# A change to a kernel

A Trainium2 kernel in Tile. Each change is traced through the code before it is run; then its result is given, and at the end why.

## The inputs

From the reference program:

~~~python
D_MODEL = 1024
BATCH = 1
SEQ = 2048
DEPTH = 1
MIX_WIDTH = D_MODEL
SB_WIDTH = D_MODEL // 2
SB_HEADS = 8
SB_HEAD_DIM = SB_WIDTH // SB_HEADS
POOL_WIDTH = MIX_WIDTH - SB_WIDTH
POOL_WINDOWS = (2, 4, 8, 16)
POOL_GROUPS = len(POOL_WINDOWS)
POOL_GROUP_DIM = POOL_WIDTH // POOL_GROUPS
IN_WIDTH = 3 * SB_WIDTH + POOL_WIDTH
D_FF = -(-8 * D_MODEL // (3 * 256)) * 256
Q_BLOCK = 128
N_MOD = 6
EPS = 1e-6
kernel_name = "hybrid_stickbreak_pool_block"
_drawn_inputs = setup_inputs
def setup_inputs(seed: int = 0) -> dict:
    key = jax.random.key(seed)
    ks = jax.random.split(key, 16)
    f32 = jnp.float32
    def nrm(k, shape, fan_in):
        return jax.random.normal(k, shape, f32) * fan_in ** -0.5
    def gain(k):
        return 1.0 + 0.05 * jax.random.normal(k, (DEPTH, D_MODEL), f32)
    return {
        "x": jax.random.normal(ks[0], (BATCH, SEQ, D_MODEL), f32),
        "c": jax.random.normal(ks[1], (BATCH, D_MODEL), f32),
        "w_cond": nrm(ks[2], (DEPTH, D_MODEL, N_MOD * D_MODEL), D_MODEL),
        "b_cond": 0.01 * jax.random.normal(ks[3], (DEPTH, N_MOD * D_MODEL), f32),
        "g_mix_pre": gain(ks[4]),
        "g_mix_post": gain(ks[5]),
        "w_in": nrm(ks[6], (DEPTH, D_MODEL, IN_WIDTH), D_MODEL),
        "w_pool": nrm(ks[7], (DEPTH, POOL_GROUPS, POOL_GROUP_DIM, POOL_GROUP_DIM), POOL_GROUP_DIM),
        "pool_scale": 1.0 + 0.1 * jax.random.normal(ks[8], (DEPTH, POOL_WIDTH), f32),
        "w_out": nrm(ks[9], (DEPTH, MIX_WIDTH, D_MODEL), MIX_WIDTH),
        "g_ffn_pre": gain(ks[10]),
        "g_ffn_post": gain(ks[11]),
        "w_gate": nrm(ks[12], (DEPTH, D_MODEL, D_FF), D_MODEL),
        "w_up": nrm(ks[13], (DEPTH, D_MODEL, D_FF), D_MODEL),
        "w_down": nrm(ks[14], (DEPTH, D_FF, D_MODEL), D_FF),
    }
def setup_inputs(seed=0):
    import zlib
    import numpy as np
    out = dict(_drawn_inputs(seed))
    spreads = {}
    factors = {'b_cond': 3.724}
    for name, (base, spread) in spreads.items():
        noise = np.random.default_rng([zlib.crc32(name.encode()), seed]).standard_normal(out[name].shape)
        drawn = base * np.exp(spread * noise) if base else spread * noise
        out[name] = __import__('jax').numpy.asarray(drawn.astype(out[name].dtype))
    for name, factor in factors.items():
        out[name] = (out[name] * factor).astype(out[name].dtype)
    return out
~~~

## The kernel

This version passes the check below.

~~~python
from contextlib import ExitStack
import concourse.bass as bass
import concourse.tile as tile
from concourse import mybir
from concourse.masks import make_identity
from concourse._compat import with_exitstack
F32 = mybir.dt.float32
F32R = mybir.dt.float32r
AF = mybir.ActivationFunctionType
ALU = mybir.AluOpType
ET = mybir.EngineType
PSUM = bass.MemoryType.PSUM
DRAM = bass.MemoryType.DRAM
P = 128
S = 2048
D = 1024
KC = D // P
HEADS = 8
DH = 64
SBW = 512
NG = 4
DFF = 2816
NF = DFF // P
TB = 512
NTB = S // TB
NT = S // P
EPS = 1e-6
NEG = -1e30
WT = 4
LAG = 2
OFF = 7
@with_exitstack
def block_kernel(ctx, tc, x, c, w_cond, b_cond, g_mix_pre, g_mix_post, w_in, w_pool,
                 pool_scale, w_out, g_ffn_pre, g_ffn_post, w_gate, w_up, w_down, out):
    nc = tc.nc
    CS, WS, WOS = nc.gpsimd, nc.gpsimd, 4
    xf = x[0]
    of = out[0]
    w_cond, w_in, w_out = w_cond[0], w_in[0], w_out[0]
    w_gate, w_up, w_down = w_gate[0], w_up[0], w_down[0]
    w_pool = w_pool[0]
    def raw(ap):
        return ap.bitcast(F32)
    def split(hi, lo, src, low=nc.vector):
        nc.scalar.copy(hi, src)
        low.tensor_tensor(lo, src, raw(hi), ALU.subtract)
    def rows(w):
        return w.rearrange("(kc p) n -> p kc n", p=P)
    def mm3(ps, terms, first=True, last=True):
        n = len(terms)
        for i, ((lh, ll), (rh, rl)) in enumerate(terms):
            nc.tensor.matmul(ps, lh, rh, start=first and i == 0, stop=False)
            nc.tensor.matmul(ps, lh, rl, start=False, stop=False)
            nc.tensor.matmul(ps, ll, rh, start=False, stop=last and i == n - 1)
    def open_pool(stack, name, bufs=1, side=None):
        kw = {"side": side} if side else {}
        return stack.enter_context(tc.tile_pool(name=name, bufs=bufs, reuse_waits="tile", **kw))
    dram = ctx.enter_context(tc.tile_pool(name="dram", bufs=1, space=DRAM))
    const = ctx.enter_context(tc.tile_pool(name="const", bufs=1))
    def dt(name, shape):
        return dram.tile(shape, F32, tag=name, name=name)
    qd = [[dt(f"qd{i}_{tb}", [2, P, TB]) for tb in range(NTB)] for i in range(4)]
    kd = [[dt(f"kd{i}_{tb}", [2, P, TB]) for tb in range(NTB)] for i in range(4)]
    vd = [dt(f"vd{i}", [TB, HEADS, P]) for i in range(NTB)]
    mtd = [dt(f"mtd{i}", [KC, P, TB]) for i in range(NTB)]
    x1d = [dt(f"x1d{i}", [P, D]) for i in range(NT)]
    h2d = [dt(f"h2d{i}", [P, KC, P]) for i in range(NT // 2)]
    f0d = [dt(f"f0d{i}", [P, TB]) for i in range(NT // 2)]
    gmd = dt("gmd", [P, D])
    gfd = dt("gfd", [P, D])
    ident = const.tile([P, P], F32, tag="ident", name="ident")
    make_identity(nc, ident)
    mhalf = const.tile([P, 1], F32, tag="mhalf", name="mhalf")
    nc.vector.memset(mhalf, -0.5)
    mods = {n: const.tile([P, KC], F32, tag=n, name=n) for n in ("am", "bm", "af", "bf")}
    def rstd_of(pool, ss, name):
        v = pool.tile([P, 1], F32, tag="rs_v", bufs=2, name=f"{name}_v")
        nc.vector.tensor_scalar(v, ss, 1.0 / D, EPS, ALU.mult, ALU.add)
        r = pool.tile([P, 1], F32, tag="rs_r", bufs=2, name=f"{name}_r")
        nc.gpsimd.tensor_tensor(r, v, mhalf, ALU.pow)
        return r
    def modulated_t(pool, new_ps, xs, a, b, name):
        for half in range(2):
            pt = new_ps(f"{name}_pt{half}")
            for j in range(4):
                kc = 4 * half + j
                nc.tensor.transpose(pt[:, j * P:(j + 1) * P], xs[:, kc * P:(kc + 1) * P], ident)
            h32 = pool.tile([P, 4, P], F32, tag="h32", bufs=2, name=f"{name}_h{half}")
            for j in range(4):
                kc = 4 * half + j
                if half:
                    nc.scalar.activation(h32[:, j, :], pt[:, j * P:(j + 1) * P], AF.Identity,
                                         bias=b[:, kc:kc + 1], scale=a[:, kc:kc + 1])
                else:
                    nc.vector.tensor_scalar(h32[:, j, :], pt[:, j * P:(j + 1) * P],
                                            a[:, kc:kc + 1], b[:, kc:kc + 1], ALU.mult, ALU.add)
            yield slice(4 * half, 4 * half + 4), h32
    ph1 = ExitStack()
    order = ExitStack()
    order.enter_context(tc.manual_schedule(engines={ET.PE, ET.Activation, ET.DVE, ET.Pool}))
    psp = ph1.enter_context(tc.tile_pool(name="ps1", bufs=2, space=PSUM, reuse_waits="tile"))
    c1 = open_pool(ph1, "c1")
    wst = open_pool(ph1, "wst", bufs=2)
    up = open_pool(ph1, "up")
    def psum(tag, bufs, name):
        return psp.tile([P, TB], F32, tag=tag, bufs=bufs, name=name)
    mm_ps = lambda name: psum("mm", 2, name)
    z_ps = lambda name: psum("z", 2, name)
    t_ps = lambda name: psum("wt", 2, name)
    av_ps = lambda name: psum("av", 2, name)
    ident_r = c1.tile([P, P], F32R, tag="ident_r", name="ident_r")
    nc.vector.tensor_copy(ident_r, ident)
    ones = c1.tile([P, P], F32, tag="ones", name="ones")
    nc.vector.memset(ones, 1.0)
    neg32 = c1.tile([P, P], F32, tag="neg32", name="neg32")
    nc.gpsimd.memset(neg32, 0.0)
    nc.gpsimd.affine_select(out=neg32, in_=neg32, compare_op=ALU.is_gt, fill=NEG, base=0,
                            pattern=[[-1, P]], channel_multiplier=1)
    neg_r = c1.tile([P, P], F32R, tag="neg_r", name="neg_r")
    nc.vector.tensor_copy(neg_r, neg32)
    rcnt = c1.tile([P, 16], F32, tag="rcnt", name="rcnt")
    for j in range(16):
        nc.gpsimd.memset(rcnt[:, j:j + 1], 1.0 / (j + 1))
    colv = c1.tile([P, 68], F32, tag="colv", name="colv")
    cs = c1.tile([P, KC], F32, tag="cs", name="cs")
    wp = [(c1.tile([P, P], F32R, tag=f"wph{g}", name=f"wph{g}"),
           c1.tile([P, P], F32R, tag=f"wpl{g}", name=f"wpl{g}")) for g in range(NG)]
    halo = [c1.tile([P, 16], F32, tag=f"halo{g}", name=f"halo{g}") for g in range(NG)]
    hts = ExitStack()
    ha = open_pool(hts, "ha", side="right")
    hb = open_pool(hts, "hb", side="right")
    pro = ExitStack()
    hc = open_pool(pro, "hc", side="right")
    tokp = open_pool(pro, "tok", bufs=2, side="right")
    condst = ExitStack()
    cond = open_pool(condst, "cond", bufs=2, side="right")
    ht = {}
    c_sb = cond.tile([P, KC], F32, tag="c", bufs=1, name="c_sb")
    nc.sync.dma_start(c_sb, c[0].rearrange("(p kc) -> p kc", p=P))
    vrows = cond.tile([P, P], F32, tag="vrows", bufs=1, name="vrows")
    nc.sync.dma_start(vrows[0:48, :], b_cond[0].rearrange("(r q) -> r q", q=P))
    nc.sync.dma_start(vrows[48:56, :], g_mix_pre[0].rearrange("(r q) -> r q", q=P))
    nc.sync.dma_start(vrows[56:64, :], g_ffn_pre[0].rearrange("(r q) -> r q", q=P))
    nc.sync.dma_start(vrows[64:68, :], pool_scale[0].rearrange("(r q) -> r q", q=P))
    nc.scalar.activation(cs, c_sb, AF.Sigmoid)
    nc.vector.tensor_tensor(cs, cs, c_sb, ALU.mult)
    tv = t_ps("tv")
    nc.tensor.transpose(tv[:, 0:68], vrows[0:68, :], ident[0:68, 0:68])
    nc.vector.tensor_copy(colv, tv[:, 0:68])
    wc_rows = w_cond.rearrange("(p kc) n -> p kc n", p=P)
    def cond_step(acc, part, kc):
        wc = cond.tile([P, D], F32, tag="wc", bufs=4, name=f"wc{part}_{kc}")
        nc.sync.dma_start(wc, wc_rows[:, kc, part * D:(part + 1) * D])
        if kc == 0:
            nc.vector.tensor_scalar_mul(acc, wc, cs[:, 0:1])
        elif part > 1 and kc % 2:
            nc.scalar.mul(wc, wc, cs[:, kc:kc + 1])
            nc.gpsimd.tensor_tensor(acc, acc, wc, ALU.add)
        else:
            nc.vector.scalar_tensor_tensor(acc, wc, cs[:, kc:kc + 1], acc, ALU.mult, ALU.add)
    def new_acc(part):
        return cond.tile([P, D], F32, tag="acc", bufs=2, name=f"acc{part}")
    def column_part(acc, part, dst):
        ps = t_ps(f"cp{part}")
        for kc in range(KC):
            nc.tensor.matmul(ps[:, kc:kc + 1], acc[:, kc * P:(kc + 1) * P], ones[:, 0:1],
                             start=True, stop=True)
        nc.vector.tensor_tensor(dst, ps[:, 0:KC], colv[:, part * KC:(part + 1) * KC], ALU.add)
    def scale_part(acc, part, dst, g0):
        column_part(acc, part, dst)
        nc.vector.scalar_tensor_tensor(dst, dst, 1.0, colv[:, g0:g0 + KC], ALU.add, ALU.mult)
    def gate_part(acc, part, g_post, dst):
        g = cond.tile([1, D], F32, tag="grow", bufs=1, name=f"gr{part}")
        nc.sync.dma_start(g, g_post)
        b = cond.tile([1, D], F32, tag="brow", bufs=1, name=f"br{part}")
        nc.sync.dma_start(b, b_cond[:, part * D:(part + 1) * D])
        o = cond.tile([P, D], F32, tag="wc", bufs=4, name=f"go{part}")
        for half in range(2):
            cols = slice(half * TB, (half + 1) * TB)
            ps = z_ps(f"gp{part}_{half}")
            nc.tensor.matmul(ps, ones, acc[:, cols], start=True, stop=False)
            nc.tensor.matmul(ps, ones[0:1, :], b[0:1, cols], start=False, stop=True)
            pg = z_ps(f"gg{part}_{half}")
            nc.tensor.matmul(pg, ones[0:1, :], g[0:1, cols], start=True, stop=True)
            nc.scalar.copy(o[:, cols], ps)
            nc.vector.tensor_tensor(o[:, cols], o[:, cols], pg, ALU.mult)
        nc.sync.dma_start(dst, o)
    def rest_of_cond():
        for part in (2, 3, 4, 5):
            acc = new_acc(part)
            for kc in range(KC):
                yield lambda: cond_step(acc, part, kc)
            if part == 2:
                yield lambda: gate_part(acc, part, g_mix_post, gmd)
            elif part == 3:
                yield lambda: column_part(acc, part, mods["bf"])
            elif part == 4:
                yield lambda: scale_part(acc, part, mods["af"], 56)
            else:
                yield lambda: gate_part(acc, part, g_ffn_post, gfd)
    def normed_rows(tb, j, xs=None):
        t0 = tb * TB + j * P
        xt = tokp.tile([P, D], F32, tag="xt", name=f"xt{tb}_{j}")
        nc.sync.dma_start(xt, xf[t0:t0 + P, :])
        if xs is None:
            xs = tokp.tile([P, D], F32, tag="xs", name=f"xs{tb}_{j}")
        ss = tokp.tile([P, 1], F32, tag="ss", name=f"ss{tb}_{j}")
        nc.scalar.activation(xs, xt, AF.Square, accum_out=ss)
        r = rstd_of(tokp, ss, f"x{tb}_{j}")
        nc.vector.tensor_scalar_mul(xs, xt, r)
        return xs
    def new_tokens(tb):
        pool = {0: ha, 1: hc, 2: hb, 3: ha}[tb]
        ht[tb] = (pool.tile([P, KC, TB], F32R, tag="hi", name=f"hth{tb}"),
                  pool.tile([P, KC, TB], F32R, tag="lo", name=f"htl{tb}"))
    def put_tokens(tb, j, xs):
        hi, lo = ht[tb]
        cols = slice(j * P, (j + 1) * P)
        for kcs, h32 in modulated_t(tokp, t_ps, xs, mods["am"], mods["bm"], f"x{tb}_{j}"):
            split(hi[:, kcs, cols], lo[:, kcs, cols], h32, nc.gpsimd if kcs.start == 0 else nc.vector)
            yield
    def token_ops(tb, normed=None):
        new_tokens(tb)
        for j in range(4):
            if normed is None:
                xs = normed_rows(tb, j)
                yield
            else:
                xs = normed[j]
            yield from put_tokens(tb, j, xs)
    def store_qk(tb, ps, dst, name):
        eh = wst.tile([P, TB], F32R, tag="eh", bufs=1, name=f"{name}_{tb}h")
        el = wst.tile([P, TB], F32R, tag="el", bufs=1, name=f"{name}_{tb}l")
        split(eh, el, ps)
        nc.sync.dma_start(dst[tb][0], raw(eh))
        nc.sync.dma_start(dst[tb][1], raw(el))
    def pool_ops(tb, ps, g):
        win = 2 << g
        u = up.tile([P, 16 + TB], F32, tag="u", name=f"u{g}_{tb}")
        def take():
            nc.scalar.copy(u[:, 16:], ps)
            nc.gpsimd.tensor_copy(u[:, 0:16], halo[g])
            nc.gpsimd.tensor_copy(halo[g], u[:, TB:TB + 16])
        yield take
        prev, step, ahead, n = u, 1, 1, 0
        while step < win:
            cur = up.tile([P, 16 + TB], F32, tag=f"us{n % 2}", name=f"us{g}_{tb}_{step}")
            yield lambda: nc.vector.tensor_tensor(cur[:, ahead:], prev[:, ahead:],
                                                  prev[:, ahead - step:16 + TB - step], ALU.add)
            prev, step, ahead, n = cur, 2 * step, ahead + 2 * step, n + 1
        m = up.tile([P, TB], F32, tag="um", name=f"um{g}_{tb}")
        def mean():
            nc.vector.scalar_tensor_tensor(m, prev[:, 16:], 1.0 / win, u[:, 16:], ALU.mult, ALU.subtract)
            if tb == 0:
                first = up.tile([P, 16], F32, tag="uf", name=f"uf{g}")
                nc.vector.tensor_tensor(first[:, 0:win], prev[:, 16:16 + win], rcnt[:, 0:win], ALU.mult)
                nc.vector.tensor_tensor(m[:, 0:win], first[:, 0:win], u[:, 16:16 + win], ALU.subtract)
        yield mean
        mh = up.tile([P, TB], F32R, tag="umh", name=f"umh{g}_{tb}")
        ml = up.tile([P, TB], F32R, tag="uml", name=f"uml{g}_{tb}")
        yield lambda: split(mh, ml, m)
        def finish():
            py = mm_ps(f"y{g}_{tb}")
            mm3(py, [(wp[g], (mh, ml))])
            y = up.tile([P, TB], F32, tag="um", name=f"uy{g}_{tb}")
            nc.vector.tensor_scalar_mul(y, py, colv[:, 64 + g:65 + g])
            nc.sync.dma_start(mtd[tb][4 + g], y)
        yield finish
    small = []
    def run_small():
        if small:
            op = next(small[0], None)
            if op is None:
                small.pop(0)
                run_small()
            else:
                op()
    base = {"q": 0, "k": SBW, "u": 3 * SBW}
    def chunk_load(chunk, th):
        kind, m = chunk
        nm = f"w{kind}{m}_{th}"
        w32 = wst.tile([P, KC, P], F32, tag="w32", name=f"{nm}_32")
        n0 = base[kind] + m * P
        nc.sync.dma_start(w32, rows(w_in)[:, :, n0:n0 + P])
        return (w32, wst.tile([P, KC, P], F32R, tag="wh", name=f"{nm}_h"),
                wst.tile([P, KC, P], F32R, tag="wl", name=f"{nm}_l"))
    def chunk_split(c, part):
        ks = slice(2 * part, 2 * part + 2)
        split(c[1][:, ks, :], c[2][:, ks, :], c[0][:, ks, :], nc.gpsimd)
    def pieces(th, chunks, tasks, loaded):
        loaded = dict(enumerate(loaded))
        for i, (n, tb) in enumerate(tasks):
            kind, m = chunks[n]
            hi, lo = ht[tb]
            nxt = tasks[i + 1][0] if i + 1 < len(tasks) else n
            if nxt != n and nxt not in loaded:
                loaded[nxt] = chunk_load(chunks[nxt], th)
                coming = loaded[nxt]
            else:
                coming = None
            w = loaded[n]
            ps = mm_ps(f"{kind}{m}_{tb}")
            for k in range(KC):
                mm3(ps, [((w[1][:, k, :], w[2][:, k, :]), (hi[:, k, :], lo[:, k, :]))],
                    first=k == 0, last=k == KC - 1)
                if coming and k % 2 == 0:
                    chunk_split(coming, k // 2)
                if k == KC - 1:
                    if kind == "u":
                        small.append(pool_ops(tb, ps, m))
                    else:
                        small.append(iter([lambda a=(tb, ps, (qd if kind == "q" else kd)[m], f"{kind}{m}"): store_qk(*a)]))
                run_small()
                yield
    def v_pieces(wvs, pool):
        for tb in range(NTB):
            hi, lo = ht[tb]
            for j in range(4):
                ps = mm_ps(f"v{tb}_{j}")
                cols = slice(j * P, (j + 1) * P)
                for k in range(KC):
                    mm3(ps, [((hi[:, k, cols], lo[:, k, cols]), (wvs[0][:, k, :], wvs[1][:, k, :]))],
                        first=k == 0, last=k == KC - 1)
                    if k == KC - 1:
                        small.append(iter([lambda a=(tb, j, ps, pool): store_v(*a)]))
                    run_small()
                    yield
    def store_v(tb, j, ps, pool):
        ve = pool.tile([P, HEADS, 2, DH], F32R, tag="ve", name=f"ve{tb}_{j}")
        split(ve[:, :, 0, :], ve[:, :, 1, :], ps.rearrange("p (h d) -> p h d", d=DH))
        nc.sync.dma_start(vd[tb][j * P:(j + 1) * P], raw(ve.rearrange("p h l d -> p h (l d)")))
    def drain_small():
        while small:
            run_small()
    def weave(main, sides):
        for n, _ in enumerate(main):
            for ops, first, every in sides:
                if n >= first and (n - first) % every == 0:
                    next(ops, None)
        for ops, _, _ in sides:
            for _ in ops:
                pass
    def rest_of_cond_ops():
        for op in rest_of_cond():
            op()
            yield
    chunks = [("u", g) for g in range(NG)] + [(kind, hp) for hp in range(4) for kind in "qk"]
    early = [hb.tile([P, 4, D], F32, tag=tag, name=f"early_{tag}") for tag in ("hi", "lo")]
    for g in range(NG):
        nc.gpsimd.memset(halo[g], 0.0)
    new_tokens(0)
    ready = [normed_rows(0, j, early[0][:, j, :]) for j in range(4)]
    loaded = [chunk_load(chunks[0], 0)]
    acc0, acc1 = new_acc(0), new_acc(1)
    for kc in range(KC):
        cond_step(acc0, 0, kc)
        if kc % 2:
            chunk_split(loaded[0], kc // 2)
    column_part(acc0, 0, mods["bm"])
    for kc in range(KC):
        cond_step(acc1, 1, kc)
    scale_part(acc1, 1, mods["am"], 48)
    loaded.append(chunk_load(chunks[1], 0))
    ready1 = []
    for j in range(4):
        for _ in put_tokens(0, j, ready[j]):
            pass
        chunk_split(loaded[1], j)
        ready1.append(normed_rows(1, j, early[1][:, j, :]))
    for g in range(NG):
        w32 = cond.tile([P, P], F32, tag="wp32", name=f"wp32_{g}")
        nc.sync.dma_start(w32, w_pool[g])
        split(wp[g][0], wp[g][1], w32, nc.gpsimd)
    tasks = [(0, 0), (1, 0), (0, 1), (1, 1)] + [(n, tb) for n in range(2, len(chunks)) for tb in range(2)]
    token1 = token_ops(1, ready1)
    next(token1)
    weave(pieces(0, chunks, tasks, loaded),
          [(token1, 0, 2), (rest_of_cond_ops(), 26, 3), (token_ops(2), 100, 6)])
    drain_small()
    condst.close()
    wvp = open_pool(pro, "wv", bufs=2, side="right")
    wvs = (wvp.tile([P, KC, SBW], F32R, tag="wvh", bufs=1, name="wvh"),
           wvp.tile([P, KC, SBW], F32R, tag="wvl", bufs=1, name="wvl"))
    for j in range(4):
        cols = slice(j * P, (j + 1) * P)
        w32 = wst.tile([P, KC, P], F32, tag="w32", name=f"wv32_{j}")
        nc.sync.dma_start(w32, rows(w_in)[:, :, 2 * SBW + j * P:2 * SBW + (j + 1) * P])
        split(wvs[0][:, :, cols], wvs[1][:, :, cols], w32)
    weave(v_pieces(wvs, wvp), [(token_ops(3), 34, 4)])
    drain_small()
    pro.close()
    att = open_pool(ph1, "att", bufs=2)
    kv = {}
    def block_loads(h, tb):
        hp, j = h // 2, h % 2
        r = slice(j * DH, (j + 1) * DH)
        kt = att.tile([P, TB], F32R, tag="kt", bufs=6, name=f"kt{h}_{tb}")
        vt = att.tile([P, 4, P], F32R, tag="vt", bufs=6, name=f"vt{h}_{tb}")
        kv[h, tb] = kt, vt
        qt = att.tile([P, 2, TB], F32R, tag="qt", name=f"qt{h}_{tb}")
        for l in range(2):
            half = slice(l * DH, (l + 1) * DH)
            nc.sync.dma_start(raw(qt[half]), qd[hp][tb][:, r, :].rearrange("l d t -> d l t"))
            nc.sync.dma_start(raw(kt[half]), kd[hp][tb][l, r, :])
        nc.sync.dma_start(raw(vt), vd[tb][:, h, :].rearrange("(b p) e -> p b e", p=P))
        return qt
    qts, prevs, avs, wss = {}, {}, {}, {}
    def weights_step(u, i):
        h, tb, sc = u
        diag = sc == tb
        kt, qt = kv[h, sc][0], qts[h, tb]
        L = (i + 1) * P if diag else TB
        nm = f"{h}_{tb}_{sc}_{i}"
        z = z_ps(f"z{nm}")
        keys = kt[:, 0:L]
        nc.tensor.matmul(z[:, 0:L], qt[:, 0, i * P:(i + 1) * P], keys, start=True, stop=False)
        nc.tensor.matmul(z[:, 0:L], qt[:, 1, i * P:(i + 1) * P], keys, start=False, stop=not diag)
        if diag:
            nc.tensor.matmul(z[:, i * P:L], ident_r, neg_r, start=False, stop=True)
        sg = att.tile([P, TB], F32, tag="sg", bufs=5, name=f"sg{nm}")
        nc.scalar.activation(sg[:, 0:L], z[:, 0:L], AF.Sigmoid, scale=0.125)
        nc.scalar.activation(z[:, 0:L], z[:, 0:L], AF.Sigmoid, scale=-0.125)
        pr = att.tile([P, TB + 1], F32, tag="pr", bufs=6, name=f"pr{nm}")
        if diag:
            nc.vector.memset(pr[:, L:L + 1], 1.0)
        else:
            nc.vector.tensor_copy(pr[:, L:L + 1], prevs[i][:, 0:1])
        nc.vector.tensor_tensor_scan(pr[:, 0:L][:, ::-1], z[:, 0:L][:, ::-1], sg[:, 0:L],
                                     pr[:, L:L + 1], ALU.mult, ALU.bypass)
        w = att.tile([P, TB], F32, tag="w", bufs=OFF + 4, name=f"w{nm}")
        nc.gpsimd.tensor_tensor(w[:, 0:L], sg[:, 0:L], pr[:, 1:L + 1], ALU.mult)
        prevs[i] = pr
        wss.setdefault(u, []).append(w)
    def turn_step(u, b):
        h, tb, sc = u
        i0 = b if sc == tb else 0
        lo0 = i0 * P
        nm = f"{h}_{tb}_{sc}_{b}"
        wt = t_ps(f"wt{nm}")
        for i in range(i0, 4):
            nc.tensor.transpose(wt[:, i * P:(i + 1) * P], wss[u][i][:, b * P:(b + 1) * P], ident)
        wh = att.tile([P, TB], F32R, tag="wth", bufs=WT, name=f"wth{nm}")
        wl = att.tile([P, TB], F32R, tag="wtl", bufs=WT, name=f"wtl{nm}")
        split(wh[:, lo0:], wl[:, lo0:], wt[:, lo0:])
        return wh, wl, lo0
    def values_step(u, b, wh, wl, lo0):
        h, tb, sc = u
        hp, j = h // 2, h % 2
        first = sc == tb and b == 0
        last = sc == 0 and b == 3
        if first:
            avs[h, tb] = av_ps(f"av{h}_{tb}")
        av = avs[h, tb]
        vb = kv[h, sc][1][:, b, :]
        nc.tensor.matmul(av[:, lo0:], vb, wh[:, lo0:], start=first, stop=False)
        nc.tensor.matmul(av[:, lo0:], vb, wl[:, lo0:], start=False, stop=last)
        if last:
            o1 = att.tile([DH, TB], F32, tag="o1", bufs=1, name=f"o1_{h}_{tb}")
            nc.scalar.copy(o1, av[DH:P, :])
            nc.vector.tensor_tensor(o1, av[0:DH, :], o1, ALU.add)
            nc.sync.dma_start(mtd[tb][hp, j * DH:(j + 1) * DH, :], o1)
    def unit_loads(u):
        h, tb, sc = u
        if sc == tb:
            qts[h, tb] = block_loads(h, tb)
    chunks = []
    for hp in range(4):
        chunks += [("q", hp), ("k", hp)]
        chunks += [("u", g) for g in {1: (0, 1), 3: (2, 3)}.get(hp, ())]
    def fillers():
        first = chunk_load(chunks[0], 1)
        for part in range(4):
            chunk_split(first, part)
        yield from pieces(1, chunks, [(n, tb) for n in range(len(chunks)) for tb in (2, 3)], [first])
        while small:
            run_small()
            yield
    fill = fillers()
    N_PIECES = 8 * 2 * len(chunks) + 10
    units = [(h, tb, sc) for h in range(HEADS) for tb in range(NTB) for sc in range(tb, -1, -1)]
    area = [2.5 if tb == sc else 4.0 for _, tb, sc in units]
    opst = ExitStack()
    wo, wo_next = None, 0
    END = 68
    START = 34
    for _ in range(START):
        next(fill)
    taken = START
    steps = [(u, i) for u in units for i in range(4)]
    waiting = []
    spent = 0.0
    for n in range(len(steps) + OFF):
        if n < len(steps):
            u, i = steps[n]
            if i == 0:
                unit_loads(u)
            weights_step(u, i)
            spent += 2.5 if u[1] == u[2] else 4.0
        if len(waiting) > LAG:
            values_step(*waiting.pop(0))
        if n >= OFF:
            u, b = steps[n - OFF]
            waiting.append((u, b, *turn_step(u, b)))
        goal = START + (N_PIECES - START) * spent / (4 * sum(area[:END]))
        while fill is not None and taken < goal:
            taken += 1
            if next(fill, 0) == 0:
                fill = None
        if fill is None and wo is None:
            hts.close()
            wop = open_pool(opst, "wo", side="right")
            wo = [(wop.tile([P, D], F32R, tag=f"woh{k}", name=f"woh{k}"),
                   wop.tile([P, D], F32R, tag=f"wol{k}", name=f"wol{k}")) for k in range(KC)]
        elif wo is not None and wo_next < KC and n % WOS == 0:
            w32 = wst.tile([P, D], F32, tag="w32", name=f"wo32_{wo_next}")
            nc.sync.dma_start(w32, w_out[wo_next * P:(wo_next + 1) * P, :])
            split(wo[wo_next][0], wo[wo_next][1], w32, WS)
            wo_next += 1
    for a in waiting:
        values_step(*a)
    assert fill is None and wo_next == KC
    order.close()
    ph1.close()
    psf = ctx.enter_context(tc.tile_pool(name="psf", bufs=8, space=PSUM, reuse_waits="tile"))
    f_ps = lambda name: psf.tile([P, TB], F32, tag="mm", name=name)
    ring = open_pool(ctx, "ring", bufs=2)
    SBT = S // 2
    NTS = SBT // P
    def ring_w(src, n):
        w32 = ring.tile([P, KC * P], F32, tag="w32", name=f"{n}_32")
        nc.sync.dma_start(w32.rearrange("p (k n) -> p k n", k=src.shape[1]), src)
        wh = ring.tile([P, KC * P], F32R, tag="wh", name=f"{n}_h")
        wl = ring.tile([P, KC * P], F32R, tag="wl", name=f"{n}_l")
        split(wh, wl, w32)
        return [w.rearrange("p (k n) -> p k n", k=src.shape[1]) for w in (wh, wl)]
    def new_h2(stack, sb):
        pool = open_pool(stack, f"h2{sb}")
        return (pool.tile([P, KC, SBT], F32R, tag="hi", name=f"h2h{sb}"),
                pool.tile([P, KC, SBT], F32R, tag="lo", name=f"h2l{sb}"))
    h2st = ExitStack()
    h2 = new_h2(h2st, 0)
    op2st = ExitStack()
    op = open_pool(op2st, "op2", bufs=2)
    gm = op.tile([P, D], F32, tag="gm", bufs=1, name="gm")
    nc.sync.dma_start(gm, gmd)
    def mix(T):
        tb, cols = T // 4, slice((T % 4) * P, (T % 4 + 1) * P)
        m32 = op.tile([P, KC, P], F32, tag="m32", bufs=1, name=f"m32_{T}")
        nc.sync.dma_start(m32, mtd[tb][:, :, cols].rearrange("k p t -> p k t"))
        mh = op.tile([P, KC, P], F32R, tag="mh", name=f"mh_{T}")
        ml = op.tile([P, KC, P], F32R, tag="ml", name=f"ml_{T}")
        split(mh, ml, m32)
        xt = op.tile([P, D], F32, tag="xt", bufs=3, name=f"xr{T}")
        nc.sync.dma_start(xt, xf[T * P:(T + 1) * P, :])
        pss = []
        for nh in range(2):
            ps = f_ps(f"mix{T}_{nh}")
            cs2 = slice(nh * TB, (nh + 1) * TB)
            mm3(ps, [((mh[:, k, :], ml[:, k, :]), (wo[k][0][:, cs2], wo[k][1][:, cs2])) for k in range(KC)])
            pss.append(ps)
        return xt, pss
    def after_mix(T, xt, pss):
        ss = op.tile([P, 2], F32, tag="ss", name=f"mss{T}")
        x1 = op.tile([P, D], F32, tag="x1", name=f"x1_{T}")
        halves = [slice(nh * TB, (nh + 1) * TB) for nh in range(2)]
        for nh in range(2):
            nc.scalar.activation(x1[:, halves[nh]], pss[nh], AF.Square, accum_out=ss[:, nh:nh + 1])
        nc.vector.tensor_tensor(ss[:, 0:1], ss[:, 0:1], ss[:, 1:2], ALU.add)
        r = rstd_of(op, ss[:, 0:1], f"mr{T}")
        for nh in range(2):
            nc.vector.scalar_tensor_tensor(x1[:, halves[nh]], pss[nh], r, gm[:, halves[nh]], ALU.mult, ALU.mult)
            nc.gpsimd.tensor_tensor(x1[:, halves[nh]], x1[:, halves[nh]], xt[:, halves[nh]], ALU.add)
        nc.sync.dma_start(x1d[T], x1)
        xs = op.tile([P, D], F32, tag="xt", bufs=3, name=f"x1s{T}")
        s2 = op.tile([P, 1], F32, tag="s2", name=f"s2_{T}")
        nc.scalar.activation(xs, x1, AF.Square, accum_out=s2)
        r2 = rstd_of(op, s2, f"fr{T}")
        nc.vector.tensor_scalar_mul(xs, x1, r2)
        return xs
    def put_h2(T, xs):
        cols = slice(T * P, (T + 1) * P)
        for kcs, h32 in modulated_t(op, f_ps, xs, mods["af"], mods["bf"], f"f{T}"):
            if T < NTS:
                split(h2[0][:, kcs, cols], h2[1][:, kcs, cols], h32)
            else:
                nc.sync.dma_start(h2d[T - NTS][:, kcs, :], h32)
    late = []
    for T in range(NT):
        m = mix(T)
        if T == NT - 1:
            opst.close()
        late.append((T, after_mix(T, *m)))
        if len(late) > 1:
            put_h2(*late.pop(0))
    def gate_up(sb, h2, G, tmp, before=None):
        for f in range(NF):
            pr = {}
            for wname, src in (("g", w_gate), ("u", w_up)):
                wh, wl = ring_w(rows(src)[:, :, f * P:(f + 1) * P], f"w{wname}{sb}_{f}")
                for tb in range(2):
                    cols = slice(tb * TB, (tb + 1) * TB)
                    ps = f_ps(f"ff{wname}{sb}_{f}_{tb}")
                    mm3(ps, [((wh[:, k, :], wl[:, k, :]), (h2[0][:, k, cols], h2[1][:, k, cols])) for k in range(KC)])
                    if wname == "g":
                        s = tmp.tile([P, TB], F32, tag="s", bufs=2, name=f"s{sb}_{f}_{tb}")
                        nc.scalar.activation(s, ps, AF.Silu)
                        pr[tb] = s
                    else:
                        nc.vector.tensor_tensor(G[:, f, cols], pr[tb], ps, ALU.mult)
    def down(sb, G, tmp, dn, between=None):
        gf = dn.tile([P, D], F32, tag="gf", bufs=1, name=f"gf{sb}")
        nc.sync.dma_start(gf, gfd)
        ss = dn.tile([P, NTS, 2], F32, tag="fss", bufs=1, name=f"fss{sb}")
        wd_rows = w_down.rearrange("(f p) n -> p f n", p=P)
        def first_half(t, ps):
            y = dn.tile([P, D], F32, tag="y", bufs=(2, 5)[sb], name=f"y0{sb}_{t}")
            nc.vector.tensor_copy(y[:, 0:TB], ps)
            nc.sync.dma_start(f0d[t], y[:, 0:TB])
            nc.scalar.activation(y[:, TB:], y[:, 0:TB], AF.Square, accum_out=ss[:, t, 0:1])
            nc.vector.tensor_scalar(ss[:, t, 0:1], ss[:, t, 0:1], 1.0 / D, EPS, ALU.mult, ALU.add)
        def fetch(t):
            x1 = dn.tile([P, D], F32, tag="x1", name=f"x1b{sb}_{t}")
            nc.sync.dma_start(x1, x1d[sb * NTS + t])
            y = dn.tile([P, D], F32, tag="y", bufs=(2, 5)[sb], name=f"y1{sb}_{t}")
            nc.sync.dma_start(y[:, 0:TB], f0d[t])
            return x1, y
        def norm(t, ps, x1, y):
            nc.scalar.activation(y[:, TB:], ps, AF.Square, accum_out=ss[:, t, 1:2])
            nc.vector.scalar_tensor_tensor(ss[:, t, 1:2], ss[:, t, 1:2], 1.0 / D, ss[:, t, 0:1], ALU.mult, ALU.add)
            nc.gpsimd.tensor_tensor(ss[:, t, 0:1], ss[:, t, 1:2], mhalf, ALU.pow)
        def finish(t, ps, x1, y):
            T = sb * NTS + t
            r = ss[:, t, 0:1]
            nc.vector.scalar_tensor_tensor(y[:, TB:], ps, r, gf[:, TB:], ALU.mult, ALU.mult)
            nc.vector.tensor_tensor(y[:, TB:], y[:, TB:], x1[:, TB:], ALU.add)
            nc.sync.dma_start(of[T * P:(T + 1) * P, TB:], y[:, TB:])
            nc.vector.scalar_tensor_tensor(y[:, 0:TB], y[:, 0:TB], r, gf[:, 0:TB], ALU.mult, ALU.mult)
            add = nc.vector if T == NT - 1 else nc.gpsimd
            add.tensor_tensor(y[:, 0:TB], y[:, 0:TB], x1[:, 0:TB], ALU.add)
            nc.sync.dma_start(of[T * P:(T + 1) * P, 0:TB], y[:, 0:TB])
        def g_split(pool, bufs, f, th):
            cols = slice(th * TB, (th + 1) * TB)
            gh = pool.tile([P, TB], F32R, tag="gh", bufs=bufs, name=f"gh{sb}_{nh}_{f}_{th}")
            gl = pool.tile([P, TB], F32R, tag="gl", bufs=bufs - 1, name=f"gl{sb}_{nh}_{f}_{th}")
            split(gh, gl, G[:, f, cols])
            return gh, gl
        def add_block(ps, i, f, g, w):
            cols = slice(i * P, (i + 1) * P)
            mm3(ps, [((g[0][:, cols], g[1][:, cols]), (w[0][:, f % 2, :], w[1][:, f % 2, :]))],
                first=f == 0, last=f == NF - 1)
        for nh in range(2):
            pss = [f_ps(f"dn{sb}_{nh}_{t}") for t in range(NTS)]
            held = 4 if sb == 1 and nh == 1 else 0
            kept = []
            for fp in range(NF // 2):
                w = ring_w(wd_rows[:, 2 * fp:2 * fp + 2, nh * TB:(nh + 1) * TB], f"wd{sb}_{nh}_{fp}")
                for f in (2 * fp, 2 * fp + 1):
                    if f >= NF - held:
                        kept.append((f, [g_split(dn, 2 * held + 1, f, th) for th in range(2)], w))
                        continue
                    for th in range(2):
                        g = g_split(tmp, 3, f, th)
                        for i in range(4):
                            add_block(pss[4 * th + i], i, f, g, w)
            if nh == 0 and between is not None:
                between()
            if nh == 0:
                for t in range(NTS):
                    first_half(t, pss[t])
                continue
            ahead = (1, 5)[sb]
            ready = [fetch(t) for t in range(ahead)]
            late = []
            with tc.manual_schedule(engines={ET.Activation, ET.DVE, ET.Pool}) if sb == 1 else ExitStack():
                for t in range(NTS):
                    for f, g, w in kept:
                        add_block(pss[t], t % 4, f, g[t // 4], w)
                    norm(t, pss[t], *ready[0])
                    late.append((t, pss[t], *ready.pop(0)))
                    if len(late) > sb:
                        finish(*late.pop(0))
                    if t + ahead < NTS:
                        ready.append(fetch(t + ahead))
                for a in late:
                    finish(*a)
    gst = ExitStack()
    put_h2(*late.pop(0))
    op2st.close()
    tmp = open_pool(gst, "tmp", side="right")
    gpool = open_pool(gst, "G", side="right")
    for sb in range(2):
        G = gpool.tile([P, NF, SBT], F32, tag="G", name=f"G{sb}")
        gate_up(sb, h2, G, tmp)
        h2st.close()
        with ExitStack() as dst:
            if sb == 0:
                h2st = ExitStack()
                h2 = new_h2(h2st, 1)
            dn = open_pool(dst, f"dn{sb}", bufs=(1, 5)[sb])
            def load_h2():
                for t in range(NTS):
                    hs = dn.tile([P, D], F32, tag="y", bufs=(2, 5)[sb], name=f"h2s{t}").rearrange("p (k t) -> p k t", k=KC)
                    nc.sync.dma_start(hs, h2d[t])
                    split(h2[0][:, :, t * P:(t + 1) * P], h2[1][:, :, t * P:(t + 1) * P], hs)
            down(sb, G, tmp, dn, load_h2 if sb == 0 else None)
    h2st.close()
    gst.close()
_INS = ["x", "c", "w_cond", "b_cond", "g_mix_pre", "g_mix_post", "w_in", "w_pool", "pool_scale",
        "w_out", "g_ffn_pre", "g_ffn_post", "w_gate", "w_up", "w_down"]
_OUT = ((1, S, D), "float32")
def kernel(**inputs):
    import numpy as _np
    import concourse.bacc as _bacc
    from concourse.bass_utils import run_bass_kernel_spmd as _run
    nc = _bacc.Bacc("TRN2", target_bir_lowering=False, num_devices=1)
    arrays, args = {}, []
    for name in _INS:
        a = _np.ascontiguousarray(inputs[name])
        arrays[f"in_{name}_dram"] = a
        args.append(nc.dram_tensor(f"in_{name}_dram", a.shape, mybir.dt.from_np(a.dtype), kind="ExternalInput").ap())
    o = nc.dram_tensor("out_0_dram", _OUT[0], F32, kind="ExternalOutput").ap()
    with tile.TileContext(nc) as tc:
        block_kernel(tc, *args, o)
    r = _run(nc, [arrays], core_ids=[0])
    return r.results[0]["out_0_dram"]
~~~

## The check

Each version is built for the chip and then run in the instruction-level simulator with its race detector on. The run must end, and the outputs must be finite and agree with the reference within bounds. A version can fail by a data race, a semaphore race, a deadlock, NaN or inf, wrong values, a read of memory that it has not written, or a refusal by the build. The simulator fills memory that was never written with NaN and refuses most reads of bytes that still belong to an earlier tile. Tile gives a tile its slot at its first write; tiles of one tag take their slots in the order in which the code first writes them, while other ready work may be reordered; a deadlock over slots is found when the kernel is built. The race detector takes semaphore waits and drains, with what follows from them, as order. Queue order serves between TensorE's matmuls and transposes, except in the row-tile case below; on another engine it does not order a compute instruction's write after an earlier compute instruction's read, whatever the distance. It also counts as data races, when nothing orders them, two engines on one PSUM bank and 32-partition quadrant, reads included; two matmuls from different row tiles of one tiling mode into one bank and quadrant; and two Pool instructions in which different Q7 cores both read or both write the same 16 partitions, the cores being counted from each operand's start partition. A wait on an engine's compute instruction covers its earlier compute instructions. Most reads of SBUF or PSUM bytes last written under another tensor's name are refused, padding included.

## Change 1, to the kernel above

~~~diff
--- before.py
+++ after.py
@@ -26,6 +26,7 @@
 NT = S // P
 EPS = 1e-6
 NEG = -1e30
+YGAP = 2
 WT = 4
 LAG = 2
 OFF = 7
@@ -85,7 +86,7 @@
             for j in range(4):
                 kc = 4 * half + j
                 nc.tensor.transpose(pt[:, j * P:(j + 1) * P], xs[:, kc * P:(kc + 1) * P], ident)
-            h32 = pool.tile([P, 4, P], F32, tag="h32", bufs=2, name=f"{name}_h{half}")
+            h32 = pool.tile([P, 4, P], F32, tag="h32", bufs=3, name=f"{name}_h{half}")
             for j in range(4):
                 kc = 4 * half + j
                 if half:
@@ -135,6 +136,7 @@
     condst = ExitStack()
     cond = open_pool(condst, "cond", bufs=2, side="right")
     ht = {}
+    lows = []
     c_sb = cond.tile([P, KC], F32, tag="c", bufs=1, name="c_sb")
     nc.sync.dma_start(c_sb, c[0].rearrange("(p kc) -> p kc", p=P))
     vrows = cond.tile([P, P], F32, tag="vrows", bufs=1, name="vrows")
@@ -190,6 +192,8 @@
             acc = new_acc(part)
             for kc in range(KC):
                 yield lambda: cond_step(acc, part, kc)
+            for _ in range(1):
+                yield lambda: None
             if part == 2:
                 yield lambda: gate_part(acc, part, g_mix_post, gmd)
             elif part == 3:
@@ -217,8 +221,16 @@
         hi, lo = ht[tb]
         cols = slice(j * P, (j + 1) * P)
         for kcs, h32 in modulated_t(tokp, t_ps, xs, mods["am"], mods["bm"], f"x{tb}_{j}"):
-            split(hi[:, kcs, cols], lo[:, kcs, cols], h32, nc.gpsimd if kcs.start == 0 else nc.vector)
+            eng = nc.gpsimd if kcs.start == 0 else nc.vector
+            def low(h=hi[:, kcs, cols], l=lo[:, kcs, cols], src=h32, eng=eng):
+                nc.scalar.copy(h, src)
+                eng.tensor_tensor(l, src, raw(h), ALU.subtract)
+            lows.append(low)
+            if len(lows) > 1:
+                lows.pop(0)()
             yield
+        if j == 3:
+            lows.pop(0)()
     def token_ops(tb, normed=None):
         new_tokens(tb)
         for j in range(4):
@@ -259,6 +271,8 @@
         mh = up.tile([P, TB], F32R, tag="umh", name=f"umh{g}_{tb}")
         ml = up.tile([P, TB], F32R, tag="uml", name=f"uml{g}_{tb}")
         yield lambda: split(mh, ml, m)
+        for _ in range(YGAP):
+            yield lambda: None
         def finish():
             py = mm_ps(f"y{g}_{tb}")
             mm3(py, [(wp[g], (mh, ml))])
@@ -374,19 +388,25 @@
     tasks = [(0, 0), (1, 0), (0, 1), (1, 1)] + [(n, tb) for n in range(2, len(chunks)) for tb in range(2)]
     token1 = token_ops(1, ready1)
     next(token1)
+    wvs = []
+    def v_weight_ops():
+        condst.close()
+        pool = open_pool(pro, "wv", bufs=2, side="right")
+        wvs.extend((pool, pool.tile([P, KC, SBW], F32R, tag="wvh", bufs=1, name="wvh"),
+                    pool.tile([P, KC, SBW], F32R, tag="wvl", bufs=1, name="wvl")))
+        for j in range(4):
+            cols = slice(j * P, (j + 1) * P)
+            w32 = wst.tile([P, KC, P], F32, tag="w32", name=f"wv32_{j}")
+            nc.sync.dma_start(w32, rows(w_in)[:, :, 2 * SBW + j * P:2 * SBW + (j + 1) * P])
+            yield
+            for part in range(4):
+                ks = slice(2 * part, 2 * part + 2)
+                split(wvs[1][:, ks, cols], wvs[2][:, ks, cols], w32[:, ks, :])
+                yield
     weave(pieces(0, chunks, tasks, loaded),
-          [(token1, 0, 2), (rest_of_cond_ops(), 26, 3), (token_ops(2), 100, 6)])
+          [(token1, 0, 2), (rest_of_cond_ops(), 26, 3), (token_ops(2), 100, 6), (v_weight_ops(), 150, 2)])
     drain_small()
-    condst.close()
-    wvp = open_pool(pro, "wv", bufs=2, side="right")
-    wvs = (wvp.tile([P, KC, SBW], F32R, tag="wvh", bufs=1, name="wvh"),
-           wvp.tile([P, KC, SBW], F32R, tag="wvl", bufs=1, name="wvl"))
-    for j in range(4):
-        cols = slice(j * P, (j + 1) * P)
-        w32 = wst.tile([P, KC, P], F32, tag="w32", name=f"wv32_{j}")
-        nc.sync.dma_start(w32, rows(w_in)[:, :, 2 * SBW + j * P:2 * SBW + (j + 1) * P])
-        split(wvs[0][:, :, cols], wvs[1][:, :, cols], w32)
-    weave(v_pieces(wvs, wvp), [(token_ops(3), 34, 4)])
+    weave(v_pieces(wvs[1:], wvs[0]), [(token_ops(3), 34, 4)])
     drain_small()
     pro.close()
     att = open_pool(ph1, "att", bufs=2)
~~~

### Trace

1. The diff, hunk by hunk.
- `YGAP = 2`: a new constant.
- `h32`: `bufs` goes from 2 to 3 in `modulated_t`, used by pools `tok` and `op2`.
- `lows = []`: a list of pending closures.
- `rest_of_cond`: one empty op before each part's closing op.
- `put_tokens`: the hi/lo split becomes a closure run one half later, with a flush at `j == 3`.
- `pool_ops`: `YGAP` empty ops between the split and `finish`, which takes a `mm` PSUM tile.
- `v_weight_ops`: `condst.close()`, opening `wv` and loading `wvh`/`wvl` through `wst` tag `w32` move into the first weave from n=150, every 2. `v_pieces` takes `wvs[1:]` and `wvs[0]`.

2. Space, for the extra 2048 bytes of `h32`. With `wv` open: const 672, c1 6784, wst 28672, up 12544, ha+hb+hc 98304, tok 8192+8192+6144+192 = 22720, wv 32768+8192 = 40960. The sum is 210656. The Trainium skill's SBUF page gives about 208 KiB usable, so it fits by about 2,200 bytes. In the mix phase: const 672, ring 24576, h2 65536, wo 65536, op2 51456, in all 207776. This fits too.

3. Does `lows` leave a half unwritten before its first read? For tb=0 the four `put_tokens` loops are exhausted; each append after the first pops one, and `j == 3` empties the list before `token1` starts. `token1` has 8 yields: one by `next(token1)`, seven at n=0,2,…,12. The resumption at n=14 reaches `if j == 3: lows.pop(0)()`. The first matmul on `ht[1]` is task 2, n=16, so it comes later. `token_ops(2)` has 12 yields, n=100…166, and flushes at 172. `token_ops(3)` yields at n=34…78 and flushes at 82; tb=3 is read from n=96, and `ht[0]`, whose `ha` slots it takes, is last read at n=31. The closure binds `h`, `l`, `src` and `eng` by default arguments. At most two `h32` tiles are live, in three slots. This closes.

4. Does `condst.close()` at n=150 come before `cond`'s last use? `rest_of_cond` now has 4 × (8+1+1) = 40 ops, run at n=26+3k, the last at 26+117 = 143. So the last `gate_part` is issued before 150. On the right side `cond` is the top pool above `tok`, so the closing order holds, and `reuse_waits="tile"` makes `wv` wait for the old readers.

5. The `w32` slots (two) in the weave. V tiles load at 150, 160, 170 and 180, and are read until 158, 168, 178 and 188. Chunk 10 loads at 152 (task 19) with splits to 158; chunk 11 loads at 168 (task 21) with splits to 174. When V2 loads at 170, V1's last split has been issued at 168 and only chunk 11 is live. Never more than two are live. The generator's 20 yields end at 188, inside the 192 trips, so `wvs` is full before `v_pieces`.

6. The empty ops in `pool_ops`. `run_small` runs one op per trip; an empty lambda is not `None`, so it consumes a trip. The length for group g is take 1, sums g+1, mean 1, split 1, gaps 2, finish 1, that is g+7: 7, 8, 9, 10. A task lasts 8 trips. Before, the lengths were 5 to 8, so the queue emptied before the next append. Now groups 2 and 3 overrun. What happens to `mm`, which has `psum("mm", 2, name)`?

7. The queue by hand. Task i appends at n=8i+7; an exhausted entry is popped and the next one runs on the same trip.
- Task 0 (u0): 7–13. Task 1 (u1): 15–22. Task 2 (u0): 23–29. Task 3 (u1): 31–38.
- Task 4 (u2, 9 ops): 39–47.
- Task 5 (u2): appended 47, runs 48–56.
- Task 6 (u3, 10 ops): appended 55, runs 57–66.
- Task 7 (u3): appended 63, runs 67–76.
- Task 8 (q0, tb 0): appended 71, `store_qk` runs at 77.

8. The `mm` tiles along that line. At n=56 `ps7` is first written while `ps6` is unread, its take coming at 57. Then `finish` of task 5 wants a third tile, `py`. Is this a cycle? `ps6` is read only by `nc.scalar.copy(u[:, 16:], ps)`, on ScalarE. Its `u` slot was last read by task 5's mean, and ScalarE has nothing before it that needs this `py`. So ScalarE frees `ps6`, and PE merely waits. The same holds at n=66: `py` waits for `ps7`, which ScalarE frees with the take of trip 67. Neither closes a cycle.

9. At n=76 the case differs. `ps8` was filled by n=71 and stays unread until `store_qk` at 77. `ps9` (q0, tb 1) was first written at n=72 and is filled until 79. Both `mm` slots are held. `finish` of task 7 issues `mm3(py, [(wp[g], (mh, ml))])` and then `nc.vector.tensor_scalar_mul(y, py, colv[:, 64 + g:65 + g])`.
- `py` needs a slot: that of `ps8`, or that of `ps9`, which is released later still.
- `ps8` is released after both readers in `split(eh, el, ps)`: a ScalarE copy and, by the default `low=nc.vector`, `low.tensor_tensor(lo, src, raw(hi), ALU.subtract)` on VectorE.
- That subtract is issued at trip 77, behind the VectorE multiply of `py` at trip 76.
- The multiply waits for the PE matmul into `py`, which waits for the slot.

10. Could the order give way? `tc.manual_schedule(engines={ET.PE, ET.Activation, ET.DVE, ET.Pool})` encloses this code and fixes the order on VectorE and PE. `ps9` cannot release either, since its remaining matmuls stand on PE behind the `py` matmul. First writes of one tag keep code order, so `py` cannot take its slot before `ps9`. All eight PSUM banks are bound to four tags of two, and tags do not lend slots. The cycle is closed: PE waits for a release that needs VectorE, and VectorE waits for PE.

11. The unchanged version, by the same count: group 3 had 8 ops from n=8i+7 to 8i+14, so each take or store ran on the trip of its append and at most one other `mm` tile was live at `finish`. The count agrees with that version passing.

12. Remaining place: the empty op in `rest_of_cond` only shifts `gate_part`; the `acc` slots (two) still serve successive parts. Nothing there.

13. Weighing. The deferred token splits, the early closing of `cond` and the moved V weights close on their trip counts, and space holds. The two empty ops lengthen the group-3 pool sequence to ten trips against eight per task, so at trip 76 a third `mm` tile is asked for while the release of the oldest sits behind it on VectorE. No timing changes this order. The forecast is a deadlock over PSUM slots, met when the kernel is built.

Verdict before the run: it deadlocks (chance of passing: 4 in 100).

### Result

The version deadlocked.

~~~text
DeadlockException: Deadlock detected!
Tile xt2_2_1595 (needed by I-1596, InstDMACopy from kernel.py::208) is waiting for a slot of tag 'xt' of pool 'tok' (bufs=2); all of that tag's slots are held by xt2_0_1309, xt2_1_1447.
Tile y3_1_1155 (needed by I-1156, InstMatmult from kernel.py::53) is waiting for a slot of tag 'mm' of pool 'ps1' (bufs=2); all of that tag's slots are held by q0_0_1065, q0_1_1124.
Tile wc4_4_1298 (needed by I-1299, InstDMACopy from kernel.py::155) is waiting for a slot of tag 'wc' of pool 'cond' (bufs=4); all of that tag's slots are held by wc4_0_1222, wc4_1_1247, wc4_2_1264, wc4_3_1284.
Tile wq2_0_32_1470 (needed by I-1471, InstDMACopy from kernel.py::298) is waiting for a slot of tag 'w32' of pool 'wst' (bufs=2); all of that tag's slots are held by wk1_0_32_1338, wq1_0_32_1234.
If the tiles on a line above must be live at the same time, raise bufs= for their tag or give some of them another tag.
  line 742, in kernel: with tile.TileContext(nc) as tc:
~~~

## Trying a fix

Step 9 found it: `y3_1` finds the `mm` slots held by `q0_0` and `q0_1`; step 10 closes the cycle. `YGAP` gives group 3 ten trips against eight per task. `YGAP = 1` still collides at trip 72, so the fix makes each sequence fit in eight.

~~~diff
--- before.py
+++ after.py
@@ -272,5 +272,5 @@
         ml = up.tile([P, TB], F32R, tag="uml", name=f"uml{g}_{tb}")
         yield lambda: split(mh, ml, m)
-        for _ in range(YGAP):
+        for _ in range(min(YGAP, NG - 1 - g)):
             yield lambda: None
         def finish():
~~~

The sequences now have 7, 8, 8 and 8 operations, so each take or store runs on the trip of its append, and `finish` comes at most seven trips later, beside one other `mm` tile. The fillers keep the same bound. Groups 0 and 1 keep both gaps, group 2 one. Remaining risk lies in what the deadlock may have hidden: the early closing of `cond` and the deferred splits. Chance of passing: 88 in 100.

The patched version passed the check.

The pass confirms the cause and shows that nothing the deadlock hid fails the check; it was not run on a chip. The patch cures the fault and gives up part of the change: group 2 keeps one gap, group 3 none. Running each `store_qk` on the trip that fills its tile would break the cycle of trip 76, but by the same count not serve in the fillers: there, at the fillers' trip 184, the `finish` of group 2 would wait for the `take` of trip 185, and an attention step's ScalarE reads of `z`, whose matmuls stand on PE behind that `finish`, come between the two. This too is counted, not run. The collision for `YGAP = 1` is counted, not run.

## Why change 1 failed

The rule, from the code and the settled points on tiles: a tag with two slots lends a third tile one only after the last use, read or write, of an earlier tile, and that use must not stand, in a fixed engine order, behind work that needs the third tile. Before the change, no pool sequence was longer than the eight trips of a task, so every `take` or `store_qk` ran on the trip of its append.

On a chip. The build stops while the instructions are being ordered, so no program exists and nothing reaches a chip.

The trace in hindsight. The forecast was right, with the cause the message names. Step 9 decided it, on the queue count of step 7; step 10 closed the cycle. The counts of these steps, recounted, agree with the code.

Step 12 is too narrow: the empty op in `rest_of_cond` shifts `column_part` and `scale_part` too, and every later operation of that generator, not only `gate_part`; nothing in the verdict hangs on it.

The result bears on step 8: the waits at trips 56 and 66 are not among the stuck tiles, and only `y3_1` is listed for `mm`. The deferred splits, the early closing of `cond` and the moved V weights of steps 3 to 5 could not be confirmed by the stopped build; the patched version keeps them unchanged and passed. No step leaned on left-out lines.

To carry over. When empty steps are added to work drained at one operation per trip, recount each sequence against the trips between appends; if it overruns, check whether a queued reader that frees a PSUM slot now stands, on an in-order engine, behind work that waits, directly or through another engine's order, for the tile that needs that slot.
